# A change to a kernel

A Trainium2 kernel in Tile. Each change is traced through the code before it is run; then its result is given, and at the end why.

## The inputs

From the reference program:

~~~python
D_MODEL = 1024
BATCH = 1
SEQ = 256
DEPTH = 2
CHUNK = 64
Q_BLOCK = 128
A_HEADS = 8
A_HEAD_DIM = 64
A_WIDTH = A_HEADS * A_HEAD_DIM
IDX_HEADS = 8
IDX_DIM = 64
TOPK_MAX = 256
B_WIDTH = 512
B_GROUPS = 8
SHORT_CONV = 3
C_WIDTH = 512
POOL_WINDOWS = (2, 4, 8, 16)
C_GROUPS = len(POOL_WINDOWS)
C_GROUP_DIM = C_WIDTH // C_GROUPS
D_HEADS = 8
D_NOPE = 64
D_ROPE = 32
D_V = 64
Q_LORA = 384
KV_LORA = 256
ROPE_BASE = 10000.0
D_FF = 2816
FFN_CONV = 3
LN_EPS = 1e-5
RMS_EPS = 1e-6
DN_ALPHA = (2 * DEPTH) ** 0.25
DN_BETA = (8 * DEPTH) ** -0.25
NEG = -1e30
EVEN_SIZES = (A_WIDTH, A_WIDTH, A_WIDTH, IDX_HEADS * IDX_DIM, IDX_DIM, IDX_HEADS,
              B_WIDTH, B_WIDTH, B_WIDTH)
EVEN_IN = sum(EVEN_SIZES)
EVEN_OUT = A_WIDTH + B_WIDTH
ODD_SIZES = (C_WIDTH, Q_LORA, KV_LORA, D_ROPE)
ODD_IN = sum(ODD_SIZES)
ODD_OUT = C_WIDTH + D_HEADS * D_V
N_EVEN = (DEPTH + 1) // 2
N_ODD = DEPTH // 2
DEPTH_2 = 1
HEAD_DIM = 64
N_HEADS_SB = 8
N_HEADS_FOX = 8
N_HEADS_MOBA = 8
def setup_inputs(seed=0):
    out = dict(first_inputs(seed))
    for name, value in second_inputs(seed + 1).items():
        if name != "x":
            out[name + "_2"] = value
    return out
def setup_inputs(seed=0):
    import zlib
    import numpy as np
    out = dict(_drawn_inputs(seed))
    spreads = {}
    factors = {'ada_b': 3.943,
     'ln_mix_g': 3.239,
     'ln_mix_b': 2.726,
     'ln_ffn_g': 3.396,
     'ln_ffn_b': 3.044,
     'q_norm_g': 8.0,
     'w_uq': 3.067,
     'kv_norm_g': 8.0,
     'norm_mix_2': 4.403,
     'norm_mlp_2': 9.459,
     'norm_final_2': 7.376}
    for name, (base, spread) in spreads.items():
        noise = np.random.default_rng([zlib.crc32(name.encode()), seed]).standard_normal(out[name].shape)
        drawn = base * np.exp(spread * noise) if base else spread * noise
        out[name] = __import__('jax').numpy.asarray(drawn.astype(out[name].dtype))
    for name, factor in factors.items():
        out[name] = (out[name] * factor).astype(out[name].dtype)
    return out
~~~

## The kernel

This version passes the check below. Parts that the changes do not touch are left out, as marked.

~~~python
import math
from contextlib import ExitStack, nullcontext
import numpy as np
import concourse.bacc as _bacc
import concourse.bass as bass
import concourse.tile as tile
from concourse import mybir
from concourse._compat import with_exitstack
from concourse.bass_utils import run_bass_kernel_spmd
F32 = mybir.dt.float32
F32R = mybir.dt.float32r
AF = mybir.ActivationFunctionType
ALU = mybir.AluOpType
AX = mybir.AxisListType
P = 128
S = 256
D = 1024
KT = D // P
DFF = 2816
NFF = DFF // P
DFF2 = 4096
NFF2 = DFF2 // P
ALPHA = 4.0 ** 0.25
LN_EPS = 1e-5
RMS_EPS = 1e-6
NEG = -1e30
BIG = 1e33
SLOT = 2080
HALF = 1040
RAW_BUFS = 3
W_BUFS = 5
LAG = 3
AHEAD = 1
SLICES = [(0, 2), (2, 2), (4, 2), (6, 1), (7, 1)]
HOLD = 5
RES_AT = 4
SLAG = 1
FR = 0.8
EARLY = 1
START_HOLD = 1
PE_GATES = [(0, 2)]
SK = [4, 4, 4, 4, 4]
PM_BUFS = 3
RATES = [2.0, 0.75, 0.5, 0.5]
VROWS = [("lmg", 16), ("lmb", 16), ("lfg", 16), ("lfb", 16), ("nm2", 8), ("nl2", 8),
         ("psc", 4), ("qng", 3), ("kvg", 2), ("ecw", 12)]
VOFF = {}
# ... lines 48 to 51 left out
NV = _o
# ... lines 53 to 57 left out
    def qk(fn):
        m = fn(q[:, None], q[None, :]).astype(np.float64)
        return np.concatenate([m[:P, :P], m[P:, :]], axis=1).astype(f)
# ... lines 61 to 100 left out
COFF, CARR = shape_constants()
NC = CARR.shape[1]
@with_exitstack
def tile_model(ctx: ExitStack, tc: tile.TileContext, I, consts_ap, out, stop=None):
    nc = tc.nc
    v, sc, te, gp = nc.vector, nc.scalar, nc.tensor, nc.gpsimd
    cpool = ctx.enter_context(tc.tile_pool(name="consts", bufs=1))
    state = ctx.enter_context(tc.tile_pool(name="state", bufs=1))
    ring = ctx.enter_context(tc.tile_pool(name="ring", bufs=W_BUFS))
    work = ctx.enter_context(tc.tile_pool(name="work", bufs=2))
    pacc = ctx.enter_context(tc.tile_pool(name="pacc", bufs=4, space=bass.MemoryType.PSUM))
    psc = ctx.enter_context(tc.tile_pool(name="psc", bufs=4, space=bass.MemoryType.PSUM))
    cnt = [0]
    def nm(s):
        cnt[0] += 1
        return f"{s}{cnt[0]}"
    ctile = cpool.tile([P, NC], F32, name="ctile")
    def C(n, a=0, b=None):
        o, w = COFF[n]
        return ctile[:, o + a:o + (w if b is None else b)]
    ident = C("ident")
    xr = state.tile([P, 2, D], F32, name="resid")
    vcol = cpool.tile([P, NV], F32, name="vcol")
    fcw = cpool.tile([P, 264], F32, name="fcw")
    cond = cpool.tile([P, KT], F32, name="cond")
    ones = cpool.tile([P, P], F32, name="ones")
    lneps = cpool.tile([P, 1], F32, name="lneps")
    rmseps = cpool.tile([P, 1], F32, name="rmseps")
    bfg = cpool.tile([8, 1], F32, name="bfg")
    gp.memset(ones, 1.0)
    gp.memset(lneps, LN_EPS)
    gp.memset(rmseps, RMS_EPS)
    def flat(name, shape):
        a = I[name]
        nd = len(a.shape)
        s = " ".join(f"d{i}" for i in range(nd))
        return a.rearrange(f"{s} -> ({s})").rearrange("(r p) -> r p", p=P)
    hT = [state.tile([P, KT, S], F32R, name="hT_hi"), state.tile([P, KT, S], F32R, name="hT_lo")]
    def hpick(a, k):
        return hT[a][:, k, :]
# ... lines 141 to 143 left out
    def pump():
        rate[1] += rate[0]
        while rate[1] >= 1.0 and pending:
            rate[1] -= 1.0
            pending.pop(0)()
        if not pending:
            rate[1] = 0.0
    def drain_until(done):
        while pending and not done():
            pending.pop(0)()
    later = []
    held = {"n": 0}
    def hold(n, **ins):
        assert n >= 0
        held.update(n=n, **ins)
    def behind(eng):
        ins = held.get(eng) if held["n"] else None
        return tc.issue_after(ins.ins) if ins is not None else nullcontext()
    def wload(src, kvsplit=False):
        a, b = src.shape[1], src.shape[2]
        raw = ring.tile([P, SLOT], F32, tag="raw", name=nm("raw"), bufs=RAW_BUFS)
# ... lines 165 to 167 left out
        for a0 in range(0, a, step):
            an = min(step, a - a0)
            r = raw[:, a0 * b:(a0 + an) * b]
            hi = ring.tile([P, HALF], F32R, tag="whi", name=nm("whi"))[:, :an * b]
            lo = ring.tile([P, HALF], F32R, tag="wlo", name=nm("wlo"))[:, :an * b]
# ... lines 173 to 191 left out
    def rows(ap2, k0, nk, c0, ncol):
        return ap2[k0 * P:(k0 + nk) * P, c0:c0 + ncol].rearrange("(k p) c -> p k c", p=P)
    def acc_tile():
        return pacc.tile([P, 512], F32, tag="acc", name=nm("acc"))
    def sc_tile():
        return psc.tile([P, 512], F32, tag="sc", name=nm("sc"))
    def mm3(out_ap, lhs, rhs, first, last):
        for n, (a, b) in enumerate(((0, 0), (0, 1), (1, 0))):
            te.matmul(out_ap, lhs(a), rhs(b), start=(first and n == 0),
                      stop=(last and n == 2), skip_group_check=True)
    def colproj(src2, c0, widths, xT, nk, evac, kc=4, pair=False):
        ncol = max(o + m for o, m in widths)
        banks = [acc_tile() for _ in range((len(widths) + 1) // 2)]
# ... lines 205 to 219 left out
    def two(ps):
        return ps.rearrange("p (a b) -> p a b", a=2)
    def cols(n):
        return [(i * P, P) for i in range(n)]
    def rowproj(src2, c0, ncol, pick, order, evac, skew=0, spread=False):
        nh = ncol // 512
        kc = 2048 // ncol
        banks = [[sc_tile() if spread and t == 0 else acc_tile() for _ in range(nh)]
                 for t in range(2)]
        nk = len(order)
        ws = {}
        def mms(i, t, hs):
            kk = order[i]
            for n, (a, b) in enumerate(((0, 0), (0, 1), (1, 0))):
                for h in hs:
                    te.matmul(banks[t][h], pick(a, kk)[:, t * P:(t + 1) * P],
                              ws[i][0](b, ws[i][1])[:, h * 512:(h + 1) * 512],
                              start=(i == 0 and n == 0), stop=(i == nk - 1 and n == 2))
        tail = nk - skew
        for i in range(0, nk, kc):
            w = wload(rows(src2, order[i], kc, c0, ncol))
            for k in range(kc):
                ws[i + k] = (w, k)
            if i < tail:
                for t in range(2):
                    for k in range(kc):
                        mms(i + k, t, range(nh))
        if skew:
            for t in range(2):
                for h in range(nh):
                    for i in range(tail, nk):
                        mms(i, t, [h])
                    evac(t, h, banks[t][h])
        else:
            for t in range(2):
                for h in range(nh):
                    evac(t, h, banks[t][h])
    def split(hi, lo, src):
        return sc.copy(hi, src), v.tensor_tensor(lo, src, hi.bitcast(F32), ALU.subtract)
    last_hT = [None]
    RES = v
    ct = work.tile([P, P], F32, tag="vt", name="ct", bufs=1)
# ... lines 262 to 267 left out
    bcol = cpool.tile([P, 2, KT], F32, name="bcol")
    sc.copy(bcol[:, 0, :], ps[:, 8:16])
    sc.activation(bcol[:, 1, :], ps[:, 16:24], AF.Identity, bias=1.0)
    def V(n, i=0, w=1):
        return vcol[:, VOFF[n] + i:VOFF[n] + i + w]
    def load_vectors():
        vt = work.tile([P, P], F32, tag="vt", name="vt", bufs=1)
        for n, src in (("lmg", "ln_mix_g"), ("lmb", "ln_mix_b"), ("lfg", "ln_ffn_g"),
                       ("lfb", "ln_ffn_b"), ("nm2", "norm_mix_2"), ("nl2", "norm_mlp_2"),
                       ("psc", "pool_scale"), ("qng", "q_norm_g"), ("kvg", "kv_norm_g"),
                       ("ecw", "ev_conv_w")):
            f = flat(src, None)
            nc.sync.dma_start(vt[VOFF[n]:VOFF[n] + f.shape[0], :], f)
        ps = sc_tile()
        te.transpose(ps[:, :NV], vt[:NV, :], ident[:NV, :NV])
        v.tensor_copy(vcol, ps[:, :NV])
    with tc.tile_pool(name="blk1", bufs=1) as b1:
        accs = {}
        modcol = b1.tile([P, 2, 6, KT], F32, name="modcol")
        moddone = set()
        def mod_chunk(l, p, k, eng):
            def go():
                if k == 0:
                    acc = b1.tile([P, D], F32, tag="macc", name=nm("macc"), bufs=2)
                    gp.memset(acc, 0.0)
                    nc.sync.dma_start(acc[0:1, :], I["ada_b"][l:l + 1, p * D:(p + 1) * D])
                    accs[l, p] = acc
                acc = accs[l, p]
                w = b1.tile([P, D], F32, tag="ada", name=nm("ada"), bufs=3)
                nc.sync.dma_start(w, I["ada_w"][l, k * P:(k + 1) * P, p * D:(p + 1) * D])
                eng.scalar_tensor_tensor(acc, w, cond[:, k:k + 1], acc, ALU.mult, ALU.add)
                if k == KT - 1:
                    finish(l, p)
            return go
        gates = {}
        def finish(l, p):
            acc = accs.pop((l, p))
            if p in (2, 5):
                g = b1.tile([P, D], F32, tag="gate", name=nm("gate"))
                for h in range(2):
                    ps = sc_tile()
                    te.matmul(ps, ones, acc[:, h * 512:(h + 1) * 512], start=True, stop=True)
                    sc.activation(g[:, h * 512:(h + 1) * 512], ps, AF.Identity, bias=1.0)
                gates[l, p] = g
            else:
                for h in range(2):
                    ps = sc_tile()
# ... lines 315 to 320 left out
        def gate_chunk(l, p, h, k):
            def go():
                c0 = p * D + h * 512
                if k == 0:
                    accs[l, p, h] = pacc.tile([P, 512], F32, tag="acc", name=nm("gacc"))
                ps = accs[l, p, h]
                if k in (0, 4):
                    brow = accs[l, p] = b1.tile([1, 256], F32, tag="brow", name=nm("brow"))
                    nc.sync.dma_start(brow, I["ada_b"][l:l + 1, c0 + k * 64:c0 + k * 64 + 256])
                w = b1.tile([P, D], F32, tag="ada", name=nm("ada"), bufs=3)
                w = w.rearrange("p (k c) -> p k c", k=2)
                nc.sync.dma_start(w, rows(I["ada_w"][l], k, 2, c0, 512))
                for i in range(2):
                    te.matmul(ps, cond[:, k + i:k + i + 1].to_broadcast([P, P]), w[:, i, :],
                              start=(k + i == 0), stop=False, skip_group_check=True)
                if k in (2, 6):
                    c = (k - 2) * 64
                    te.matmul(ps[:, c:c + 256], ones[0:1, :], accs[l, p], start=False,
                              stop=(k == 6), skip_group_check=True)
                if k == KT - 2:
                    if (l, p) not in gates:
                        gates[l, p] = b1.tile([P, D], F32, tag="gate", name=nm("gate"))
                    sc.activation(gates[l, p][:, h * 512:(h + 1) * 512], ps, AF.Identity, bias=1.0)
                    if h == 1:
                        moddone.add((l, p))
            return go
        def queue_mod(l, p, eng):
            if (l, p) in PE_GATES:
                for h in range(2):
                    for k in range(0, KT, 2):
                        pending.append(gate_chunk(l, p, h, k))
                return
            for k in range(KT):
                pending.append(mod_chunk(l, p, k, eng))
        def need(l, p):
            drain_until(lambda: (l, p) in moddone)
        def to_hT(xh, A, B):
            banks = [sc_tile() for _ in range(KT // 2)]
            for t in range(2):
                for f in range(KT):
                    te.transpose(banks[f // 2][:, (f % 2) * S + t * P:(f % 2) * S + (t + 1) * P],
                                 xh[t][:, f * P:(f + 1) * P], ident)
            for fp in range(KT // 2):
                ps = banks[fp]
                hf = work.tile([P, 2, S], F32, tag="hf", name=nm("hf"))
                f = 2 * fp
                if B is None:
                    act0 = sc.activation(hf[:, 0, :], ps[:, 0:S], AF.Copy, scale=A[:, f:f + 1])
                    v.tensor_scalar(hf[:, 1, :], ps[:, S:], A[:, f + 1:f + 2], None, ALU.mult)
                else:
                    act0 = sc.activation(hf[:, 0, :], ps[:, 0:S], AF.Identity, scale=A[:, f:f + 1],
                                  bias=B[:, f:f + 1])
                    v.tensor_scalar(hf[:, 1, :], ps[:, S:], A[:, f + 1:f + 2], B[:, f + 1:f + 2],
                                    ALU.mult, ALU.add)
                if fp == 0:
                    hold(HOLD, dve=norm_ins["dve"], act=act0)
                last_hT[0] = split(hT[0][:, f:f + 2, :], hT[1][:, f:f + 2, :], hf)[1]
        norm_ins = {}
        def stats_half(st, s, h):
            v.bn_stats(st[:, h, :], s[:, h * 512:(h + 1) * 512])
        def norm_rows(s, st, eps, ms, into=None, apply=True):
            mv = work.tile([P, 2], F32, tag="bmv", name=nm("bmv"))
            v.bn_aggr(mv, st)
            rs = work.tile([P, 1], F32, tag="brs", name=nm("brs"))
            if ms:
                m2 = work.tile([P, 1], F32, tag="bm2", name=nm("bm2"))
                v.scalar_tensor_tensor(m2, mv[:, 0:1], mv[:, 0:1], mv[:, 1:2], ALU.mult, ALU.add)
                sc.activation(rs, m2, AF.Sqrt, bias=eps)
            else:
                sc.activation(rs, mv[:, 1:2], AF.Sqrt, bias=eps)
            v.reciprocal(rs, rs)
            xh = s
            if ms:
                xh = into if into is not None else work.tile([P, D], F32, tag="xh", name=nm("xh"))
            if not apply:
                return xh, rs
            for h in range(2):
                c = slice(h * 512, (h + 1) * 512)
                if ms:
                    i = v.tensor_scalar(xh[:, c], s[:, c], rs, None, ALU.mult)
                else:
                    i = v.tensor_scalar(xh[:, c], s[:, c], mv[:, 0:1], rs, ALU.subtract, ALU.mult)
            norm_ins["dve"] = i
            return xh
        def new_stats():
            return work.tile([P, 2, 6], F32, tag="bst", name=nm("bst"))
        def mod_AB(l, psh, psc_, g, b):
            A = b1.tile([P, KT], F32, tag="mA", name=nm("mA"), bufs=2)
            B = b1.tile([P, KT], F32, tag="mB", name=nm("mB"), bufs=2)
            s1 = modcol[:, l, psc_, :]
            if g is None:
                v.tensor_scalar(A, s1, 1.0, None, ALU.add)
                return A, modcol[:, l, psh, :]
            v.scalar_tensor_tensor(A, s1, 1.0, g, ALU.add, ALU.mult)
            v.scalar_tensor_tensor(B, s1, 1.0, b, ALU.add, ALU.mult)
            v.tensor_tensor(B, B, modcol[:, l, psh, :], ALU.add)
            return A, B
        def bcast(name, l):
            t = b1.tile([P, D], F32, tag="lnrow", name=nm("lnrow"))
            with tc.issue_after(last_dma[0].ins):
                nc.sync.dma_start(t, I[name][l].partition_broadcast(P))
            return t
        class Block1Out:
            def __init__(self, G, gname, bname, l, alpha, last=None):
                self.G, self.alpha, self.last = G, alpha, last
                self.g, self.b, self.l = gname, bname, l
                self.s = [work.tile([P, D], F32, tag="xh", name=nm("xh")) for _ in range(2)]
                self.st = [new_stats() for _ in range(2)]
                self.xh = [None, None]
            def evac(self, t, h, ps):
                c = slice(h * 512, (h + 1) * 512)
                v.tensor_tensor(self.s[t][:, c], ps, self.G[:, c], ALU.mult)
                v.tensor_tensor(self.s[t][:, c], self.s[t][:, c], xr[:, t, c], ALU.add)
                stats_half(self.st[t], self.s[t], h)
                if h == 1:
                    if self.last is None:
                        self.xh[t] = norm_rows(self.s[t], self.st[t], lneps, False)
                    else:
                        g, b = self.last
                        mv, rs = self.rstd(t)
                        st = new_stats()
                        for q in range(2):
                            c = slice(q * 512, (q + 1) * 512)
                            v.scalar_tensor_tensor(self.s[t][:, c], self.s[t][:, c], mv[:, 0:1],
                                                   g[:, c], ALU.subtract, ALU.mult)
                            v.scalar_tensor_tensor(xr[:, t, c], self.s[t][:, c], rs, b[:, c],
                                                   ALU.mult, ALU.add)
                            stats_half(st, xr[:, t, :], q)
                        self.xh[t] = norm_rows(xr[:, t, :], st, rmseps, True, self.s[t])
            def rstd(self, t):
                mv = work.tile([P, 2], F32, tag="bmv", name=nm("bmv"))
                v.bn_aggr(mv, self.st[t])
                rs = work.tile([P, 1], F32, tag="brs", name=nm("brs"))
                sc.activation(rs, mv[:, 1:2], AF.Sqrt, bias=lneps)
                v.reciprocal(rs, rs)
                return mv, rs
            def residual(self):
                with tc.issue_after(last_hT[0].ins):
                    self.residual_now()
            def residual_now(self):
                g = bcast(self.g, self.l)
                for t in range(2):
                    RES.scalar_tensor_tensor(xr[:, t, :], self.xh[t], self.alpha, g, ALU.mult, ALU.mult)
                b = bcast(self.b, self.l)
                for t in range(2):
                    RES.scalar_tensor_tensor(xr[:, t, :], b, self.alpha, xr[:, t, :], ALU.mult, ALU.add)
        def softmax_rows(ap, L, act=False):
            nmx = ap.tile([P, 2], F32, tag="nmx", name=nm("nmx"), bufs=4)
            sums = ap.tile([P, 2], F32, tag="sums", name=nm("sums"), bufs=4)
            Pm = ap.tile([P, 384], F32, tag="Pm", name=nm("Pm"), bufs=PM_BUFS)
            for t, c in ((0, slice(0, P)), (1, slice(P, 384))):
                v.tensor_reduce(nmx[:, t:t + 1], L[:, c], AX.X, ALU.max, negate=True)
                sc.activation(Pm[:, c], L[:, c], AF.Exp, bias=nmx[:, t:t + 1],
                              accum_out=sums[:, t:t + 1])
            v.reciprocal(sums, sums)
            for t, c in ((0, slice(0, P)), (1, slice(P, 384))):
                if act:
                    sc.activation(Pm[:, c], Pm[:, c], AF.Copy, scale=sums[:, t:t + 1])
                else:
                    v.tensor_scalar(Pm[:, c], Pm[:, c], sums[:, t:t + 1], None, ALU.mult)
            return Pm
        def probs_T(ap, Pm):
            pt = sc_tile()
            for b in range(3):
                te.transpose(pt[:, b * P:(b + 1) * P], Pm[:, b * P:(b + 1) * P], ident)
            PT = ap.tile([P, 384], F32, tag="PT", name=nm("PT"), bufs=2)
            sc.copy(PT, pt[:, :384])
            return PT
        def pv(o, h, vt_, PT):
            r = o[(h % 2) * 64:(h % 2) * 64 + 64, :]
            te.matmul(r[:, 0:S], vt_[:, 0, h * 64:(h + 1) * 64], PT[:, 0:S], start=True, stop=False,
                      skip_group_check=True)
            te.matmul(r[:, P:S], vt_[:, 1, h * 64:(h + 1) * 64], PT[:, S:384], start=False,
                      stop=True, skip_group_check=True)
        def scores(h, qT, kz):
            s = sc_tile()
            for t, c in ((0, slice(0, P)), (1, slice(P, 384))):
                te.matmul(s[:, c], qT[:, h // 2, t * P:(t + 1) * P], kz[:, h, 0:(t + 1) * P],
                          start=True, stop=True, skip_group_check=True)
            return s
        def attn_pairs(ap, logits, vt_, yT, f0, act=False):
            o = None
            Pm = {}
# ... lines 504 to 517 left out
        def new_kz(ap, tag="kz", bufs=1):
            kz = ap.tile([P, 8, S], F32, tag=tag, name=nm(tag), bufs=bufs)
            k2 = kz.rearrange("p (a two) s -> p two a s", two=2)
            gp.memset(k2[64:128, 0], 0.0)
            gp.memset(k2[0:64, 1], 0.0)
            return kz
        def kz_evac(kz):
            k4 = kz.rearrange("p (a b two) s -> p a two b s", b=2, two=2)
            def ev(j, ps):
                sc.copy(k4[0:64, j, 0], two(ps)[0:64])
                sc.copy(k4[64:128, j, 1], two(ps)[64:128])
            return ev
        def q_evac(qT, scale):
            def ev(j, ps):
                sc.activation(qT[:, 2 * j:2 * j + 2, :], two(ps), AF.Copy, scale=scale)
            return ev
        def start(ap, w, qT, kz, qi, ev_ki):
            banks = [acc_tile() for _ in range(4)] + [sc_tile() for _ in range(3)]
            xT = ap.tile([P, KT, S], F32, tag="yT0", name="xT")
            accs0 = [b1.tile([P, D], F32, tag="macc", name=nm("macc"), bufs=2) for _ in range(2)]
            accs0 = [a.rearrange("p (two c) -> p two c", two=2) for a in accs0]
            def acc_of(f0, n):
                return accs0[f0 // 4][:, :, (f0 % 4) * P:(f0 % 4 + n) * P]
            spare = [0]
            def ada_tile():
                spare[0] += 1
                i = (spare[0] - 1) % 6
                if i < 3:
                    return b1.tile([P, D], F32, tag="ada", name=nm("ada"), bufs=3)
                if i == 3:
                    return ap.tile([P, 2, 512], F32, tag="vt_", name=nm("ada")).rearrange(
                        "p a b -> p (a b)")
                if i == 4:
                    return ap.tile([P, 4, S], F32, tag="ycv", name=nm("ada")).rearrange(
                        "p a b -> p (a b)")
                return ap.tile([P, KT, S], F32, tag="yT1", name=nm("ada")).rearrange(
                    "p a b -> p (a b)")[:, :D]
            def mod_slice(f0, nf):
# ... lines 556 to 558 left out
                for k0 in range(0, KT, kn):
# ... lines 560 to 563 left out
                    for k in range(kn):
                        if k0 + k == 0:
                            sc.activation(a2, r4[:, k], AF.Copy, scale=cond[:, 0:1])
                        else:
                            v.scalar_tensor_tensor(a2, r4[:, k], cond[:, k0 + k:k0 + k + 1], a2,
                                                   ALU.mult, ALU.add)
            def prep(f0, nf):
# ... lines 571 to 575 left out
                AB = b1.tile([P, 4], F32, tag="AB", name=nm("AB"), bufs=2)
                v.reduce_sum(AB[:, :2 * nf], ps[:, :2 * nf * P].rearrange("p (a b) -> p a b", b=P),
                             AX.X)
                AB = AB[:, :2 * nf].rearrange("p (a b) -> p a b", a=2)
                v.tensor_tensor(AB, AB, bcol[:, :, f0:f0 + nf], ALU.add)
                hf = work.tile([P, 2, S], F32, tag="hf", name=nm("hf"))
# ... lines 582 to 585 left out
            def load(f0, nf, ins):
                if START_HOLD:
                    hold(100, dve=ins[1], act=ins[0])
                ws = [wload(rows(w, f0, nf, 0, D)), wload(rows(w, f0, nf, 1536, 584))]
                hold(0)
                return ws
            def mms(f0, nf, ws):
                out = []
                for k in range(nf):
                    kk = f0 + k
                    for j in range(13):
                        wj, o = (ws[0], j * P) if j < 8 else (ws[1], (j - 8) * P)
                        m = P if j < 12 else 72
                        out.append((banks[j // 2][:m, (j % 2) * S:(j % 2) * S + S], wj, k, o, m, kk,
                                    kk == 0 and j % 2 == 0))
                return out
            def run(ms):
                for ps, wj, k, o, m, kk, first in ms:
                    mm3(ps, lambda i: wj(i, k)[:, o:o + m], lambda i: hT[i][:, kk, :], first,
                        kk == KT - 1)
# ... lines 606 to 636 left out
        def even_mixer(G):
            w = I["ev_w_in"][0]
            with tc.tile_pool(name="even", bufs=1) as ap:
                qi = ap.tile([P, 4, S], F32, tag="qi", name="qi")
                kiz = ap.tile([P, 2, S], F32, name="kiz")
                wiT = ap.tile([8, S], F32, name="wiT")
                ws = ap.tile([P, 2, 8], F32, name="ws")
                qT = ap.tile([P, 4, S], F32, name="qT")
# ... lines 645 to 647 left out
                def ev_ki(ps):
                    sc.copy(kiz[0:64, 0, :], ps[0:64, :])
                    sc.copy(kiz[64:128, 1, :], ps[0:64, :])
                    sc.copy(wiT, ps[64:72, :])
# ... lines 652 to 659 left out
                score = ap.tile([P, 384], F32, name="score")
                qs = ((0, slice(0, P)), (1, slice(P, 384)))
                for h in range(8):
# ... lines 663 to 667 left out
                    rel = ap.tile([P, 384], F32, tag="L", name=nm("rel"), bufs=2)
# ... lines 669 to 676 left out
                left = ap.tile([P, 384], F32, name="left")
                for t, c in qs:
                    for r in range(8):
                        src = score if r == 0 else left
                        m8 = ap.tile([P, 8], F32, tag="m8", name=nm("m8"), bufs=2)
                        v.max(m8, src[:, c])
                        v.match_replace(left[:, c], m8, src[:, c], -3e38)
                dm = ap.tile([P, 384], F32, name="dm")
                v.tensor_tensor(dm, left, score, ALU.is_equal)
                v.scalar_tensor_tensor(dm, dm, BIG, C("adist"), ALU.mult, ALU.add)
                yT = [ap.tile([P, 8, S], F32R, tag=f"yT{i}", name=nm("yT")) for i in range(2)]
                vt_ = ap.tile([P, 2, 512], F32, tag="vt_", name="vt_")
                rowproj(w, 1024, 512, hpick, range(KT), lambda t, h, ps: sc.copy(vt_[:, t, :], ps))
                def logits(h):
                    s = scores(h, qT, kz)
                    L = ap.tile([P, 384], F32, tag="L", name=nm("L"), bufs=2)
                    v.scalar_tensor_tensor(L, dm, -(2.0 ** -(h + 1)), s[:, :384], ALU.mult, ALU.add)
                    return L
                attn_pairs(ap, logits, vt_, yT, 0, True)
                cx = ap.tile([P, 4, S], F32, tag="qi", name="cx")
                y = ap.tile([P, 4, S], F32, tag="ycv", name="ycv")
                def ev_cx(j2, ps):
                    c = slice(2 * j2, 2 * j2 + 2)
                    v.tensor_tensor(cx[:, c, :], two(ps), cx[:, c, :], ALU.mult)
                    for j in (2 * j2, 2 * j2 + 1):
                        sc.activation(y[:, j, :], cx[:, j, :], AF.Copy, scale=V("ecw", 8 + j))
                        v.scalar_tensor_tensor(y[:, j, 1:], cx[:, j, :S - 1], V("ecw", 4 + j),
                                               y[:, j, 1:], ALU.mult, ALU.add)
                        v.scalar_tensor_tensor(y[:, j, 2:], cx[:, j, :S - 2], V("ecw", j),
                                               y[:, j, 2:], ALU.mult, ALU.add)
                def ev_b(j2, ps):
                    c = slice(2 * j2, 2 * j2 + 2)
                    f = slice(4 + 2 * j2, 6 + 2 * j2)
                    v.tensor_tensor(y[:, c, :], two(ps), y[:, c, :], ALU.mult)
                    split(yT[0][:, f, :], yT[1][:, f, :], y[:, c, :])
# ... lines 712 to 719 left out
        def odd_mixer(G):
            w = I["od_w_in"][0]
            with tc.tile_pool(name="odd", bufs=1) as ap:
                lat = ap.tile([P, 5, S], F32, tag="lat", name="lat")
                kh = ap.tile([96, 8, S], F32, name="kh")
                qh = ap.tile([96, 8, S], F32, name="qh")
                kr = ap.tile([96, S], F32, name="kr")
                ln_ = [ap.tile([P, 5, S], F32R, tag=f"latn{i}", name=nm("latn")) for i in range(2)]
                ssq = sc_tile()
                def ev_lat(j0):
                    def ev(j, ps):
                        kk = j0 + j
                        sc.copy(lat[:, kk, :], ps)
                        sq = ap.tile([P, S], F32, tag="ptmp", name=nm("latsq"), bufs=3)
                        sc.activation(sq, ps, AF.Square)
                        i = 0 if kk < 3 else 1
                        te.matmul(ssq[:, i * S:(i + 1) * S], ones, sq, start=(kk == 0),
                                  stop=(kk in (2, 4)), skip_group_check=True)
                    return ev
                colproj(w, 512, cols(3), hT, KT, ev_lat(0))
                def ev_kv(j, ps):
                    if j < 2:
                        ev_lat(3)(j, ps)
                    else:
                        sc.copy(kr[64:96, :], ps[64:96, :])
                colproj(w, 896, [(0, P), (P, P), (192, 96)], hT, KT, ev_kv)
                rb = ap.tile([P, 2, S], F32, name="rb")
# ... lines 747 to 756 left out
                def rope(dst, src):
                    ps = sc_tile()
                    te.matmul(ps[:96, :S], C("swap", 0, 96)[:96], src[0:96, :], start=True, stop=True)
                    t1 = ap.tile([P, S], F32, tag="ptmp", name=nm("rope1"), bufs=3)
                    v.tensor_tensor(t1[64:96], ps[64:96, :S], C("sin")[64:96], ALU.mult)
                    t2 = ap.tile([P, S], F32, tag="ptmp", name=nm("rope2"), bufs=3)
                    v.tensor_tensor(t2[64:96], src[64:96, :], C("cos")[64:96], ALU.mult)
                    v.tensor_tensor(dst, t1[64:96], t2[64:96], ALU.add)
# ... lines 765 to 767 left out
                yc = [ap.tile([P, 4, S], F32R, name=nm("yc")) for i in range(2)]
                pw = ap.tile([P, 4, P], F32, name="poolw")
                nc.sync.dma_start(pw, I["pool_w"][0].rearrange("g c d -> c g d"))
                def ev_u(j, ps):
                    u = ap.tile([P, S], F32, tag="u", name=nm("u"), bufs=2)
                    sc.copy(u, ps)
                    cur = u
                    for i in range(j + 1):
                        sh = 1 << i
                        nx = ap.tile([P, S], F32, tag="ptmp", name=nm("ptmp"), bufs=3)
# ... lines 778 to 791 left out
                def ev_q(j0):
                    def ev(j, ps):
                        sc.copy(qh[:, j0 + j, :], ps)
                        rope(qh[64:96, j0 + j, :], qh[:, j0 + j, :])
                    return ev
# ... lines 797 to 808 left out
                vt_ = ap.tile([P, 5, S], F32, tag="lat", name="vt_o").rearrange("p a b -> p (a b)")
# ... lines 810 to 817 left out
                def logits(h):
                    s = sc_tile()
                    for t, c in ((0, slice(0, P)), (1, slice(P, 384))):
                        te.matmul(s[:, c], qh[:, h, t * P:(t + 1) * P], kh[:, h, 0:(t + 1) * P],
                                  start=True, stop=True, skip_group_check=True)
                    L = ap.tile([P, 384], F32, tag="L", name=nm("L"), bufs=2)
                    v.scalar_tensor_tensor(L, s[:, :384], 96 ** -0.5, C("adm"), ALU.mult, ALU.add)
                    return L
                yd = [ap.tile([P, 5, S], F32R, tag=f"latn{i}", name=nm("yd")) for i in range(2)]
# ... lines 827 to 833 left out
        def ffn(l, G_of, alpha):
            wu = I["ffn_w_up"][l]
            with tc.tile_pool(name="ffn", bufs=1) as fp:
                hid = [fp.tile([P, NFF, S], F32R, name=nm("hid")) for _ in range(2)]
                last = None
                if l == 1:
                    last = [fp.tile([P, D], F32, name=nm("lastrow")) for _ in range(2)]
                    for t_, n_ in zip(last, ("ln_ffn_g", "ln_ffn_b")):
                        sc.dma_start(t_, I[n_][l].partition_broadcast(P))
                def conv(ps2, j0):
                    uu = fp.tile([P, 2, S], F32, tag="cu", name=nm("cu"), bufs=3)
                    for i in range(2):
                        j, u, ps = j0 + i, uu[:, i, :], ps2[:, i * S:(i + 1) * S]
                        wc = [fcw[:, (l * 3 + k) * 44 + j:(l * 3 + k) * 44 + j + 1] for k in range(3)]
                        sc.activation(u, ps, AF.Copy, scale=wc[2])
                        v.scalar_tensor_tensor(u[:, 1:], ps[:, :S - 1], wc[1], u[:, 1:], ALU.mult,
                                               ALU.add)
                        v.scalar_tensor_tensor(u[:, 2:], ps[:, :S - 2], wc[0], u[:, 2:], ALU.mult,
                                               ALU.add)
                    return uu
                for cp in range(NFF // 2):
                    vals = []
                    def ev_val(_, ps):
                        vals.append(conv(ps, 2 * cp))
                    def ev_gate(_, ps):
                        u = conv(ps, NFF + 2 * cp)
                        sc.activation(u, u, AF.Silu)
                        v.tensor_tensor(u, u, vals[0], ALU.mult)
                        c = slice(2 * cp, 2 * cp + 2)
                        split(hid[0][:, c, :], hid[1][:, c, :], u)
# ... lines 864 to 869 left out
        def setup_rest():
            nc.sync.dma_start(ctile[:, P:], consts_ap[:, P:])
            fv = work.tile([P, D], F32, tag="xh", name="fv")[:88, :384].rearrange(
# ... lines 873 to 883 left out
        def dump():
            for t in range(2):
                nc.sync.dma_start(out[t * P:(t + 1) * P, :], xr[:, t, :])
        for l in range(2):
# ... lines 888 to 892 left out
            A, B = mod_AB(l, 3, 4, V("lmg", 8 * l, 8), V("lmb", 8 * l, 8))
# ... lines 894 to 904 left out
            if l == 0:
                need(1, 1)
                need(1, 0)
                A, B = mod_AB(1, 0, 1, V("lfg", 0, 8), V("lfb", 0, 8))
# ... lines 909 to 915 left out
    st2, xh2 = {}, {}
    w = I["w_in_2"][0]
    with tc.tile_pool(name="blk2", bufs=1) as bp:
        br = [bp.tile([P, 12, S], F32R, name=nm("br")) for _ in range(2)]
        with tc.tile_pool(name="att2", bufs=2) as ap:
            def qkv(base, scale, extra=None):
                qT = ap.tile([P, 4, S], F32, tag="qT2", name=nm("qT2"))
                kz = new_kz(ap, bufs=2)
                vt_ = ap.tile([P, 2, 512], F32, tag="vt2", name=nm("vt2"))
# ... lines 925 to 928 left out
                    def ev2(j, ps):
                        if j == 2:
                            extra(ps[:, :S])
                        else:
                            ev(j, ps)
# ... lines 934 to 940 left out
            def stick_a(h):
                z = zs[h] = sc_tile()
                te.matmul(z[:, 0:S], kz[:, h, 0:P], qT[:, h // 2, :], start=True, stop=False,
                          skip_group_check=True)
                te.matmul(z[:, S:384], kz[:, h, P:S], qT[:, h // 2, P:S], start=False, stop=True,
                          skip_group_check=True)
                a = sps[h] = ap.tile([P, 384], F32, tag="L", name=nm("sa"), bufs=2)
                e = ap.tile([P, 384], F32, tag="Pm", name=nm("se"), bufs=PM_BUFS)
                sc.activation(a, z[:, :384], AF.Abs)
                sc.activation(e, a, AF.Exp, scale=-1.0)
                sc.activation(e, e, AF.Ln, bias=1.0)
                v.scalar_tensor_tensor(a, z[:, :384], 0.0, e, ALU.max, ALU.add)
                v.tensor_tensor(a, a, C("pm01"), ALU.mult)
            def stick_b(h):
                z, a = zs.pop(h), sps.pop(h)
                te.matmul(z[:, 0:S], C("ntail"), a[:, 0:S], start=False, stop=False,
                          skip_group_check=True)
                te.matmul(z[:, S:384], C("ntail"), a[:, S:384], start=False, stop=False,
                          skip_group_check=True)
                te.matmul(z[:, P:S], C("ntone"), a[:, S:384], start=False, stop=True,
                          skip_group_check=True)
                e2 = ap.tile([P, 384], F32, tag="PT", name=nm("PT"))
                v.tensor_tensor(e2, z[:, :384], C("pmneg"), ALU.add)
                sc.activation(e2, e2, AF.Exp)
                return e2
# ... lines 966 to 981 left out
            ls = bp.tile([8, S], F32, name="ls")
            la = bp.tile([8, S], F32, name="la")
            def ev_f(ps):
                sc.activation(ls, ps[0:8, :], AF.Identity, bias=bfg)
                sc.activation(la, ls, AF.Abs)
                sc.activation(la, la, AF.Exp, scale=-1.0)
                sc.activation(la, la, AF.Ln, bias=1.0)
                v.scalar_tensor_tensor(ls, ls, 0.0, la, ALU.min, ALU.subtract)
            qT, kz, vt_ = qkv(3080, 0.125, ev_f)
            def logits_c(h):
                s = scores(h, qT, kz)
                L = ap.tile([P, 384], F32, tag="L", name=nm("L"), bufs=2)
                v.scalar_tensor_tensor(L, C("cdist"), -(2.0 ** -(h + 1)), s[:, :384], ALU.mult,
                                       ALU.add)
                return L
            attn_pairs(ap, logits_c, vt_, br, 8)
            lsT = bp.tile([P, 2, 8], F32, name="lsT")
            cq = bp.tile([P, 2, 8], F32, name="cq")
# ... lines 1000 to 1004 left out
            te.matmul(ps[:, 0:8], C("tri", 0, P), lsT[:, 0, :], start=True, stop=True,
                      skip_group_check=True)
            te.matmul(ps[:, 8:16], ones, lsT[:, 0, :], start=False, stop=False, skip_group_check=True)
            te.matmul(ps[:, 8:16], C("tri", 0, P), lsT[:, 1, :], start=False, stop=True,
                      skip_group_check=True)
            sc.copy(cq, ps[:, :16].rearrange("p (a b) -> p a b", a=2))
            qT, kz, vt_ = qkv(1536, 0.125)
            def logits_b(h):
                cb = sc_tile()
                te.matmul(cb[:, 0:S], lsT[:, 0, h:h + 1].to_broadcast([P, P]), C("tri"), start=True,
                          stop=False, skip_group_check=True)
                te.matmul(cb[:, P:S], lsT[:, 1, h:h + 1].to_broadcast([P, P]), C("tri", 0, P),
                          start=False, stop=True, skip_group_check=True)
                cm = ap.tile([P, 384], F32, tag="cbm", name=nm("cbm"))
                v.tensor_tensor(cm[:, 0:P], C("cm", 0, P), cb[:, 0:P], ALU.subtract)
                v.tensor_tensor(cm[:, P:384], C("cm", P, 384), cb[:, 0:S], ALU.subtract)
                s = scores(h, qT, kz)
                L = ap.tile([P, 384], F32, tag="L", name=nm("L"), bufs=2)
# ... lines 1023 to 1027 left out
        with tc.tile_pool(name="mix2", bufs=1) as mp:
            mT = [mp.tile([P, KT, S], F32R, name=nm("mT")) for _ in range(2)]
            for dg in range(2):
                mx = bp.tile([P, 4, S], F32, tag="mx", name=nm("mx"))
                for n in (0, 2, 1):
                    gt = bp.tile([P, 4, S], F32, tag="gt", name=nm("gt"), bufs=2)
                    def ev_g(j, ps):
                        sc.activation(gt[:, 2 * j:2 * j + 2, :], two(ps), AF.Sigmoid)
                    def ev_l(j, ps):
                        c = slice(2 * j, 2 * j + 2)
                        f = slice(4 * dg + 2 * j, 4 * dg + 2 * j + 2)
                        if n == 0:
                            v.tensor_tensor(mx[:, c, :], two(ps), gt[:, c, :], ALU.mult)
                        else:
                            v.tensor_tensor(gt[:, c, :], two(ps), gt[:, c, :], ALU.mult)
                            v.tensor_tensor(mx[:, c, :], mx[:, c, :], gt[:, c, :], ALU.add)
                        if n == 1:
                            split(mT[0][:, f, :], mT[1][:, f, :], mx[:, c, :])
# ... lines 1046 to 1048 left out
            def ev_o(t, h, ps):
                c = slice(h * 512, (h + 1) * 512)
                v.tensor_tensor(xr[:, t, c], ps, xr[:, t, c], ALU.add)
                if h == 0:
                    st2[t] = new_stats()
                stats_half(st2[t], xr[:, t, :], h)
                if h == 1:
                    xh2[t] = norm_rows(xr[:, t, :], st2[t], rmseps, True)
            rowproj(I["w_out_2"][0], 0, D, lambda a, k: mT[a][:, k, :], range(KT), ev_o, SK[3])
    if stop == "b2mix":
        dump()
        return
    to_hT(xh2, V("nl2", 0, 8), None)
    with tc.tile_pool(name="mlp2", bufs=1) as fp:
        hid = [fp.tile([P, NFF2, S], F32R, name=nm("hid2")) for _ in range(2)]
        gfin = fp.tile([P, D], F32, name="gfin")
        sc.dma_start(gfin, I["norm_final_2"].partition_broadcast(P))
        for cp in range(NFF2 // 4):
            def ev_up(j, ps):
                c = slice(4 * cp + 2 * j, 4 * cp + 2 * j + 2)
                u = fp.tile([P, 2, S], F32, tag="cu", name=nm("cu"), bufs=3)
                sc.activation(u, two(ps), AF.Relu)
                v.tensor_tensor(u, u, u, ALU.mult)
                split(hid[0][:, c, :], hid[1][:, c, :], u)
            colproj(I["w_up_2"][0], cp * 512, cols(4), hT, KT, ev_up, pair=True)
        def ev_d(t, h, ps):
            c = slice(h * 512, (h + 1) * 512)
            v.tensor_tensor(xr[:, t, c], ps, xr[:, t, c], ALU.add)
            if h == 0:
                st2[t] = new_stats()
            stats_half(st2[t], xr[:, t, :], h)
            if h == 1:
                xh, rs = norm_rows(xr[:, t, :], st2[t], rmseps, True, apply=False)
                for q in range(2):
                    c = slice(q * 512, (q + 1) * 512)
                    v.scalar_tensor_tensor(xh[:, c], xr[:, t, c], rs, gfin[:, c], ALU.mult, ALU.mult)
                    nc.sync.dma_start(out[t * P:(t + 1) * P, c], xh[:, c])
        rowproj(I["w_down_2"][0], 0, D, lambda a, k: hid[a][:, k, :], range(NFF2), ev_d, SK[4], True)
def build(nc, names_shapes, stop=None):
    aps = {}
    for n, (shape, dt) in names_shapes.items():
        aps[n] = nc.dram_tensor(f"in_{n}_dram", list(shape), dt, kind="ExternalInput").ap()
    cap = nc.dram_tensor("in_consts_dram", list(CARR.shape), F32, kind="ExternalInput").ap()
    out = nc.dram_tensor("out_0_dram", [1, S, D], F32, kind="ExternalOutput").ap()
    with tile.TileContext(nc) as tc:
        tile_model(tc, aps, cap, out[0], stop)
def kernel(**inputs):
    nc = _bacc.Bacc("TRN2", target_bir_lowering=False, num_devices=1)
    arrays = {f"in_{n}_dram": np.ascontiguousarray(a) for n, a in inputs.items()}
    build(nc, {n: (np.asarray(a).shape, mybir.dt.from_np(np.asarray(a).dtype))
               for n, a in inputs.items()})
    arrays["in_consts_dram"] = CARR
    r = run_bass_kernel_spmd(nc, [arrays], core_ids=[0])
    return r.results[0]["out_0_dram"]
~~~

## The check

Each version is built for the chip and then run in the instruction-level simulator with its race detector on. The run must end, and the outputs must be finite and agree with the reference within bounds. A version can fail by a data race, a semaphore race, a deadlock, NaN or inf, wrong values, a read of memory that it has not written, or a refusal by the build. The simulator fills memory that was never written with NaN and refuses most reads of bytes that still belong to an earlier tile. Tile gives a tile its slot at its first write; tiles of one tag take their slots in the order in which the code first writes them, while other ready work may be reordered; a deadlock over slots is found when the kernel is built. The race detector takes semaphore waits and drains, with what follows from them, as order. Queue order serves between TensorE's matmuls and transposes, except in the row-tile case below; on another engine it does not order a compute instruction's write after an earlier compute instruction's read, whatever the distance. It also counts as data races, when nothing orders them, two engines on one PSUM bank and 32-partition quadrant, reads included; two matmuls from different row tiles of one tiling mode into one bank and quadrant; and two Pool instructions in which different Q7 cores both read or both write the same 16 partitions, the cores being counted from each operand's start partition. A wait on an engine's compute instruction covers its earlier compute instructions. Most reads of SBUF or PSUM bytes last written under another tensor's name are refused, padding included.

## Change 1, to the kernel above

~~~diff
--- before.py
+++ after.py
@@ -38,10 +38,10 @@
 FR = 0.8
 EARLY = 1
 START_HOLD = 1
-PE_GATES = [(0, 2)]
+PE_GATES = [(0, 2), (0, 5), (1, 2), (1, 5)]
 SK = [4, 4, 4, 4, 4]
 PM_BUFS = 3
-RATES = [2.0, 0.75, 0.5, 0.5]
+RATES = [3.0, 1.0, 0.5, 0.5]
 VROWS = [("lmg", 16), ("lmb", 16), ("lfg", 16), ("lfb", 16), ("nm2", 8), ("nl2", 8),
          ("psc", 4), ("qng", 3), ("kvg", 2), ("ecw", 12)]
 VOFF = {}
~~~

### Trace

1. The diff has two parts.
 - `PE_GATES` grows from `(0, 2)` to all four gates. `(0,5)`, `(1,2)` and `(1,5)` move from `mod_chunk`/`finish` to `gate_chunk`. They now touch tags `acc` (PSUM, 4 slots), `brow` (1), `ada` (3) and `gate` (1).
 - `RATES` goes from 2.0, 0.75 to 3.0, 1.0 for the first two phases, so more queued closures run per `pump`.

2. Are the matmul operands legal and complete for the new gates? Chunks run k = 0, 2, 4, 6. The bank is `[P, 512]` F32, 2 KiB, exactly one bank. `start` is true only at k+i == 0, and `stop` comes with the bias at k = 6. At k = 2, c = 0 covers columns 0..255; at k = 6, c = 256 covers 256..511. The `brow` row loads ada_b at c0 for k = 0 and at c0+256 for k = 4. `cond` and `ones` are SBUF tiles. The sum over eight K rows plus bias equals what `finish` takes from `macc`, and both add `bias=1.0`. Values agree.

3. Do dictionary keys clash? `accs[l, p, h]` holds the bank and `accs[l, p]` the row; `finish` is not called for these pairs. `moddone.add((l, p))` comes at h == 1, k == 6, so `need` still terminates. Each gate still counts 8 closures (2 halves of 4), the same as `KT` before. This closes.

4. Single-slot `brow`: k = 0 writes, k = 2 reads, k = 4 writes a new tile, k = 6 reads. Nothing overlaps in code order, and `ada` is freed by the chunk's own two matmuls. Neither tag alone forms a cycle.

5. What frees a gacc bank? Only `sc.activation(gates[l, p][:, h * 512:(h + 1) * 512], ps, ...)` at k = 6. For h = 0 that is the first write of a new `gate` tile, so it needs the single `gate` slot. For `(0,2)` there is no earlier gate in that slot. For the three added pairs there is: the preceding gate, live until its last `v.tensor_tensor(self.s[t][:, c], ps, self.G[:, c], ALU.mult)` in `Block1Out.evac`.

6. What do those evacuations need? The output `rowproj` with ncol = 1024 has nh = 2. Without `spread`, it takes 2 x 2 = 4 `acc_tile()`, every slot of `pacc`. All four (t, h) evacuations read G, so the gate frees only once all four banks have been written.

7. Can a new gacc be written before that rowproj's fourth bank? If so: bank four waits for the gacc, since the other three banks cannot be finished and evacuated first (their later weights need `whi` slots, 5 in all, that bank four's own matmuls still have to read); the gacc waits for the activation; the activation waits for the `gate` slot; that slot waits for the evacuation of bank four. Reordering ready work cannot break this ring. If the gacc comes after all four banks, it is simply fifth and waits for an evacuation, which is harmless.

8. How far does the queue get? The pump sites and queue order are in partly omitted code (`wload`, `colproj`, `attn_pairs`, `ffn`, the main loop), so this is an estimate from printed shapes, taking one pump per weight load and queue order by p. After `start`, the even mixer has about 2 loads for V and 6 for the three 512-wide projections, 8 in all. At 2.0 that is 16 closures, `(0,2)` and `(0,3)`; the four output loads add 8 and finish `(0,4)`. At 3.0 it is 24 before the output rowproj, so its first load can reach `(0,5)` k = 0 right before the first bank write.

9. FFN of layer 0, same estimate: 22 up-projection loads. After the first mixer at 3.0, the 32 closures of layer 0 are gone, and the 16 of `(1,0)`/`(1,1)` come next. At 1.0 the up loads finish those and run about 6 more, reaching `(1,2)` and its two gacc banks before the down rowproj. Gate `(0,5)` is unread until that rowproj evacuates. The ring of step 7 would form again, with two banks taken, if that rowproj took all four `acc` slots.

10. Was this shape harmless before? The old `finish` held `sc_tile` banks while waiting for `gate`, and rowproj without `spread` takes none of those, so the ring lacked its PSUM link. The old `(0,2)` lacked the gate link. The change joins both.

11. Could a bank race or mixed accumulation come first? The Trainium skill on PSUM says a `first_mm` clears a whole bank per quadrant, but each gacc tile has its own bank, so groups stay apart. That closes.

12. Ranking: values, keys and operands hold. The slot ring between `acc` and `gate` is the one fault, depending on pump timing in code left out, though the raised rates push gate chunks ahead of two output projections. The forecast is a deadlock over slots, found when the kernel is built.

Verdict before the run: it deadlocks (chance of passing: 20 in 100).

### Result

The version deadlocked.

~~~text
DeadlockException: Deadlock detected!
Tile whi306_1740 (needed by I-1742, InstTensorCopy from kernel.py::179) is waiting for a slot of tag 'whi' of pool 'ring' (bufs=5); all of that tag's slots are held by whi282_1631, whi284_1635, whi293_1683, whi295_1687, whi304_1736.
Tile macc548_3608 (needed by I-3609, InstMemset from kernel.py::292) is waiting for a slot of tag 'macc' of pool 'blk1' (bufs=2); all of that tag's slots are held by macc338_1902, macc407_2493.
Tile acc280_1628 (needed by I-1670, InstMatmult from kernel.py::235) is waiting for a slot of tag 'acc' of pool 'pacc' (bufs=4); all of that tag's slots are held by acc277_1625, acc278_1626, acc279_1627, gacc286_1639.
Tile gate298_1696 (needed by I-1697, InstActivation from kernel.py::343) is waiting for a slot of tag 'gate' of pool 'blk1' (bufs=1); all of that tag's slots are held by gate147_917.
Tile brow308_1744 (needed by I-1745, InstDMACopy from kernel.py::329) is waiting for a slot of tag 'brow' of pool 'blk1' (bufs=1); all of that tag's slots are held by brow300_1699.
Tile ada310_1750 (needed by I-1751, InstDMACopy from kernel.py::332) is waiting for a slot of tag 'ada' of pool 'blk1' (bufs=3); all of that tag's slots are held by ada301_1701, ada302_1705, ada309_1746.
Tile raw342_1964 (needed by I-1965, InstDMACopy from kernel.py::165) is waiting for a slot of tag 'raw' of pool 'ring' (bufs=3); all of that tag's slots are held by raw303_1734, raw311_1756, raw333_1892.
If the tiles on a line above must be live at the same time, raise bufs= for their tag or give some of them another tag.
  line 1098, in kernel: build(nc, {n: (np.asarray(a).shape, mybir.dt.from_np(np.asarray(a).dtype))
  line 1093, in build: with tile.TileContext(nc) as tc:
~~~

## Trying a fix

Step 7 found this ring: `acc280` waits behind `gacc286`, whose activation I-1697 needs `gate298`, while `gate147` holds the only `gate` slot. A second gate slot would break it; sharing three slots with `macc` supplies it without adding another 4 KiB per partition.

~~~diff
--- before.py
+++ after.py
@@ -289,5 +289,5 @@
             def go():
                 if k == 0:
-                    acc = b1.tile([P, D], F32, tag="macc", name=nm("macc"), bufs=2)
+                    acc = b1.tile([P, D], F32, tag="macc", name=nm("macc"), bufs=3)
                     gp.memset(acc, 0.0)
                     nc.sync.dma_start(acc[0:1, :], I["ada_b"][l:l + 1, p * D:(p + 1) * D])
@@ -340,5 +340,5 @@
                 if k == KT - 2:
                     if (l, p) not in gates:
-                        gates[l, p] = b1.tile([P, D], F32, tag="gate", name=nm("gate"))
+                        gates[l, p] = b1.tile([P, D], F32, tag="macc", name=nm("gate"), bufs=3)
                     sc.activation(gates[l, p][:, h * 512:(h + 1) * 512], ps, AF.Identity, bias=1.0)
                     if h == 1:
@@ -535,5 +535,5 @@
             banks = [acc_tile() for _ in range(4)] + [sc_tile() for _ in range(3)]
             xT = ap.tile([P, KT, S], F32, tag="yT0", name="xT")
-            accs0 = [b1.tile([P, D], F32, tag="macc", name=nm("macc"), bufs=2) for _ in range(2)]
+            accs0 = [b1.tile([P, D], F32, tag="macc", name=nm("macc"), bufs=3) for _ in range(2)]
             accs0 = [a.rearrange("p (two c) -> p two c", two=2) for a in accs0]
             def acc_of(f0, n):
~~~

The old gate, the next gate and one accumulator fit in three slots, so `gacc286` can drain before the evacuation that releases `gate147`. The space total stays as it was: two `macc` slots plus one `gate` slot become three equal slots. The new risk is an accumulator first written ahead of a gate in the shared order, or a gate three places ahead at the raised rates. Each accumulator should free itself through `finish`, so a pass is likely. Chance of passing: 77 in 100.

The patched version passed the check.

The run confirms that three shared slots end the ring and that no later fault stops this build or simulation; the patched version was not run on a chip. The patch cures the fault for the check and keeps all four gates and both rates. It gives up the slot kept for gates: with two gates live, one slot is left to accumulators. `finish` still names tag `gate`, which no gate reaches while `PE_GATES` lists all four.

## Why change 1 failed

The rule that decides the case comes from the check's statement: Tile gives a tile its slot at its first write, and tiles of one tag are first written in code order. The fourth bank of `rowproj` therefore cannot go ahead of a gate bank that the code writes earlier. Before the change only (0,2) took an `acc` bank, and no earlier gate held the `gate` slot that its release needed.

On a chip. The build stops while the instructions are being ordered, so no program exists and nothing reaches a chip.

The trace in hindsight. The forecast was right. Steps 5 to 7 decided it. The message prints two of the ring's links, bank four behind the gacc and the activation behind the `gate` slot, and also whi306 behind the `whi` slots that bank four's matmuls still have to read, which keeps acc277 to acc279 from being finished and freed; the rest follows from the code.

Step 8 rested on left-out lines, as it says: one pump per load was assumed. The names whi282, whi284, gacc286 fit its "right before the first bank write". Step 9's count of 22 loads also rests on left-out lines. Whether its second ring, at the layer 0 down projection, could form was not tested by the failing version, since the build stopped at the earlier one. The patched version keeps (1,2) in `PE_GATES` and the rate of 1.0 and passes, so no such ring forms with the shared slots; whether it would have formed with one `gate` slot is not shown.

To carry over. When queued work is moved into a PSUM tag that a later projection fills completely, check whether the bank's only release must first write a tile of a tag whose slots may all stay held until that projection's evacuations; here that tag had one slot. Also check whether a faster queue can put the queued bank's first write ahead of the projection's last bank.
